# A change to a kernel

A Trainium2 kernel in Tile. Each change is traced through the code before it is run; then its result is given, and at the end why.

## The inputs

From the reference program:

~~~python
D_MODEL = 1024
BATCH = 1
SEQ = 128
DEPTH = 2
DEC_BATCH = 1
DEC_SEQ = 512
PAST_LEN = 256
GRID_W = 64
HEAD_DIM = 64
MIX_WIDTH = D_MODEL
DIFF_WIDTH = MIX_WIDTH // 2
GQA_WIDTH = MIX_WIDTH - DIFF_WIDTH
DIFF_HEADS = DIFF_WIDTH // (2 * HEAD_DIM)
GQA_Q_HEADS = GQA_WIDTH // HEAD_DIM
GQA_KV_HEADS = 2
GQA_REP = GQA_Q_HEADS // GQA_KV_HEADS
DIFF_QK_COLS = 2 * DIFF_HEADS * HEAD_DIM
DIFF_V_COLS = DIFF_HEADS * 2 * HEAD_DIM
GQA_Q_COLS = GQA_Q_HEADS * HEAD_DIM
GQA_KV_COLS = GQA_KV_HEADS * HEAD_DIM
IN_COLS = 2 * DIFF_QK_COLS + DIFF_V_COLS + GQA_Q_COLS + 2 * GQA_KV_COLS
IN_SPLITS = (DIFF_QK_COLS,
             2 * DIFF_QK_COLS,
             2 * DIFF_QK_COLS + DIFF_V_COLS,
             2 * DIFF_QK_COLS + DIFF_V_COLS + GQA_Q_COLS,
             2 * DIFF_QK_COLS + DIFF_V_COLS + GQA_Q_COLS + GQA_KV_COLS)
FFN_HIDDEN = ((8 * D_MODEL + 3 * 256 - 1) // (3 * 256)) * 256
Q_BLOCK = 128
ROPE_THETA = 10000.0
EPS = 1e-6
~~~

The reference program's inputs, by name, type and shape:

~~~text
x_prompt: float32 [1, 128, 1024]
x_sample: float32 [1, 512, 1024]
cache_diff_k: float32 [1, 2, 256, 4, 2, 64]
cache_diff_v: float32 [1, 2, 256, 4, 128]
cache_gqa_k: float32 [1, 2, 256, 2, 64]
cache_gqa_v: float32 [1, 2, 256, 2, 64]
c: float32 [1, 1024]
c_ctx: float32 [1024]
w_mod: float32 [2, 1024, 6144]
b_mod: float32 [2, 6144]
norm_attn: float32 [2, 1024]
w_in: float32 [2, 1024, 2304]
q_norm_a: float32 [2, 64]
k_norm_a: float32 [2, 64]
lambda_q1: float32 [2, 64]
lambda_k1: float32 [2, 64]
lambda_q2: float32 [2, 64]
lambda_k2: float32 [2, 64]
subln: float32 [2, 128]
q_norm_b: float32 [2, 64]
k_norm_b: float32 [2, 64]
w_out: float32 [2, 1024, 1024]
norm_ffn: float32 [2, 1024]
w_gate_up: float32 [2, 1024, 5632]
w_down: float32 [2, 2816, 1024]
~~~

## The kernel

This version passes the check below. Lines that stand in the diff are not repeated here, as marked.

~~~python
import math
import numpy as np
import concourse.bacc as bacc
import concourse.bass as bass
import concourse.tile as tile
from concourse import mybir
from concourse.bass_utils import run_bass_kernel_spmd
from concourse.masks import make_identity
F32 = mybir.dt.float32
F32R = mybir.dt.float32r
I32 = mybir.dt.int32
AF = mybir.ActivationFunctionType
ALU = mybir.AluOpType
AX = mybir.AxisListType
PSUM = bass.MemoryType.PSUM
P = 128
D = 1024
KC = D // P
DEPTH = 2
SEQ = 128
DEC = 512
NT = SEQ + DEC
NTILE = NT // P
PAST = 256
HID = 2816
GRID_W = 64
HD = 64
EPS = 1e-6
HALF = NT // 2
NKEY = DEC + SEQ + PAST
CTX0 = DEC
OLD0 = DEC + SEQ
PARTS = (8, 8, 6)
class Net:
    def __init__(self, nc, tc, ins, outs, pools):
        self.nc, self.tc, self.ins, self.outs = nc, tc, ins, outs
        self.sb, self.ps = pools
        self.flip = 0
# ... lines 39 to 49 stand in the diff
        if bias is None:
            nc.scalar.activation(hi, src, AF.Copy)
            nc.vector.tensor_tensor(lo, src, hi.bitcast(F32), ALU.subtract)
        else:
            nc.scalar.activation(hi, src, AF.Identity, bias=bias)
            nc.vector.scalar_tensor_tensor(lo, src, bias, hi.bitcast(F32), ALU.add, ALU.subtract)
    def rsqrt(self, out, src, scale, n):
        v = self.nc.vector
        a = self.t([P, 32], "rs_a", bufs=2)[:, :n]
        b = self.t([P, 32], "rs_b", bufs=2)[:, :n]
        c = self.t([P, 32], "rs_c", bufs=2)[:, :n]
        v.tensor_scalar(a, src, scale, EPS, ALU.mult, ALU.add)
        v.tensor_scalar(b.bitcast(I32), a.bitcast(I32), 1, None, ALU.logical_shift_right)
        v.tensor_scalar(c.bitcast(I32), b.bitcast(I32), -1, 0x5F3759DF, ALU.mult, ALU.add)
        for i in range(3):
            v.scalar_tensor_tensor(b, c, -0.5, a, ALU.mult, ALU.mult)
            v.tensor_tensor(b, b, c, ALU.mult)
            v.scalar_tensor_tensor(out if i == 2 else c, b, 1.5, c, ALU.add, ALU.mult)
    def setup(self):
        nc, ins = self.nc, self.ins
        self.ident = self.t([P, P], "ident")
        make_identity(nc, self.ident)
        self.ones = self.t([P, 1], "ones")
        nc.vector.memset(self.ones, 1.0)
        self.rope = self.t([P, 4, 2 * HD], "rope")
        self.rows = []
        for l in range(DEPTH):
            r = self.t([P, P], "rows", bufs=2)
            nc.vector.memset(r, 0.0)
            nc.sync.dma_start(r[0:48], ins["b_mod"][l].rearrange("(r c) -> r c", c=P))
            nc.sync.dma_start(r[48:56], ins["norm_attn"][l].rearrange("(r c) -> r c", c=P))
            nc.sync.dma_start(r[56:64], ins["norm_ffn"][l].rearrange("(r c) -> r c", c=P))
            nc.sync.dma_start(r[64:65], ins["subln"][l:l + 1])
            if l == 0:
                nc.sync.dma_start(r[72:80], ins["c"].rearrange("o (r c) -> (o r) c", c=P))
                nc.sync.dma_start(r[80:88], ins["c_ctx"].rearrange("(r c) -> r c", c=P))
            self.rows.append(r)
        self.vec, self.modT = [], []
        for l in range(DEPTH):
            pt = self.mm()
            nc.tensor.transpose(pt[:, 0:P], self.rows[l], self.ident)
            v = self.t([P, 96], "vec", bufs=2)
            nc.vector.tensor_copy(v, pt[:, 0:96])
            self.vec.append(v)
            self.modT.append(self.t([P, 48, 2], "modT", bufs=2))
        self.cT = self.t([P, KC, 32], "cT")
        nc.vector.memset(self.cT, 0.0)
        nc.scalar.activation(self.cT[:, :, 0], self.vec[0][:, 72:80], AF.Silu)
        nc.scalar.activation(self.cT[:, :, 1], self.vec[0][:, 80:88], AF.Silu)
    def setup_layers(self):
        nc, ins = self.nc, self.ins
        nc.sync.dma_start(self.rope, ins["rope"].rearrange("(t p) d -> p t d", p=P))
        self.gain, self.nlam = [], []
        for l in range(DEPTH):
            g = self.t([P, 4, HD], "gain", bufs=2)
            for i, n in enumerate(("q_norm_a", "k_norm_a", "q_norm_b", "k_norm_b")):
                nc.sync.dma_start(g[:, i], ins[n][l].partition_broadcast(P))
            lv = self.t([P, 4, HD], "P", bufs=3)
            for i, n in enumerate(("lambda_q1", "lambda_q2", "lambda_k1", "lambda_k2")):
                nc.sync.dma_start(lv[:, i], ins[n][l].partition_broadcast(P))
            for i in (0, 2):
                nc.vector.tensor_scalar(g[:, i], g[:, i], HD ** -0.5, None, ALU.mult)
            self.gain.append(g)
            s = self.t([P, 2], "lams", bufs=1)
            nc.vector.tensor_tensor(lv[:, 0:2], lv[:, 0:2], lv[:, 2:4], ALU.mult)
            nc.vector.tensor_reduce(s, lv[:, 0:2], AX.X, ALU.add)
            nc.scalar.activation(s, s, AF.Exp)
            lam = self.t([P, 1], "lam", bufs=2)
            init = 0.8 - 0.6 * math.exp(-0.3 * l)
            nc.vector.scalar_tensor_tensor(lam, s[:, 0:1], init, s[:, 1:2], ALU.add, ALU.subtract)
            self.nlam.append(lam)
            nc.vector.tensor_scalar(self.vec[l][:, 64:65], self.vec[l][:, 64:65], 1.0 - init, None, ALU.mult)
    def load_x(self):
        nc, ins = self.nc, self.ins
        self.xT = [self.t([P, NT], f"x{k}") for k in range(KC)]
        halves = {}
        for h in range(2):
            for t in range(NTILE):
                xt = self.t([P, 512], f"k{h * NTILE + t}")
                src = ins["x_prompt"][0] if t == 0 else ins["x_sample"][0, (t - 1) * P:t * P]
                nc.sync.dma_start(xt, src[:, h * 512:(h + 1) * 512])
# ... lines 131 to 152 stand in the diff
        for i in range(4):
            nc.tensor.transpose(pt[:, i * P:(i + 1) * P], m[:, i * P:(i + 1) * P], self.ident)
        for c in range(2):
            src = pt.rearrange("p (i j c) -> p j i c", i=4, j=4)[:, :, :, c]
# ... lines 157 to 162 stand in the diff
        self.ssq = self.t([P, NT], "PT", bufs=2)
    def stat_add(self, k):
        nc = self.nc
        if k == 0:
            nc.scalar.activation(self.ssq, self.xT[0], AF.Square)
        else:
            sq = self.t([P, NT], "P", bufs=3)
            nc.scalar.activation(sq, self.xT[k], AF.Square)
            nc.vector.tensor_tensor(self.ssq, self.ssq, sq, ALU.add)
    def scale_vec(self, l, which):
        nc = self.nc
        a = self.t([P, KC, 2], "A", bufs=2)
        off = 48 if which == 0 else 56
        mo = 8 if which == 0 else 32
        for c in range(2):
            nc.vector.scalar_tensor_tensor(a[:, :, c], self.modT[l][:, mo:mo + KC, c], 1.0,
                                           self.vec[l][:, off:off + KC], ALU.add, ALU.mult)
        return a
    def norm(self, l, which):
        nc = self.nc
        a = self.scale_vec(l, which)
        sh = 0 if which == 0 else 3
        st = self.mm()
        for t in range(NTILE):
# ... lines 187 to 193 stand in the diff
        hi = [self.t([P, NT], f"hi{k}", F32R) for k in range(KC)]
        lo = [self.t([P, NT], f"lo{k}", F32R) for k in range(KC)]
        segs = ((0, P, 1), (P, HALF, 0), (HALF, NT, 0))
        for s, e, c in segs:
            for k in range(KC):
                tmp = self.t([P, NT], "Q", bufs=6)[:, 0:e - s]
                nc.vector.scalar_tensor_tensor(tmp, self.xT[k][:, s:e], a[:, k, c:c + 1], rb[:, s:e],
                                               ALU.mult, ALU.mult)
                self.split(hi[k][:, s:e], lo[k][:, s:e], tmp, bias=self.m(l, sh, k, c))
        return hi, lo
    def wstream(self):
        ins = self.ins
        specs = []
        def rows(w):
            return lambda c0, n: lambda raw: [(raw[:, :, 0:n], w[:, c0:c0 + n].rearrange("(k p) c -> p k c", p=P))]
        for l in range(DEPTH):
            w = ins["w_in"][l]
            for b in self.blocks:
                c0 = b[1]
                key = ("in", l, c0)
                if b[0] == "qb":
                    r0 = b[2]
                    def load(raw, w=w, r0=r0):
                        out = []
                        for r in range(2):
                            for g in range(2):
                                c = 1536 + g * 256 + (r0 + r) * HD
                                out.append((raw[:, :, (2 * r + g) * HD:(2 * r + g + 1) * HD],
                                            w[:, c:c + HD].rearrange("(k p) c -> p k c", p=P)))
                        return out
                else:
                    load = rows(w)(c0, 256)
                for i in range(2):
                    specs.append((key, KC, load, (slice(4 * i, 4 * i + 4), slice(0, 256)), [4, 256]))
            w = ins["w_out"][l]
            for c0 in range(0, D, 256):
                def load(raw, w=w, c0=c0):
                    out = [(raw[:, 0:4, :], w[0:512, c0:c0 + 256].rearrange("(k p) c -> p k c", p=P))]
                    for g in range(2):
                        out.append((raw[g * 64:(g + 1) * 64, 4:8, :],
                                    w[512 + g * 256:512 + (g + 1) * 256, c0:c0 + 256].rearrange("(r p) c -> p r c", p=HD)))
                    return out
                for i in range(2):
                    specs.append((("out", l, c0), KC, load, (slice(0, KC), slice(i * P, (i + 1) * P)), [KC, P]))
            j0 = 0
            for n in PARTS:
                w = ins["w_gate_up"][l]
                for j in range(j0, j0 + n, 2):
                    for i in range(2):
                        for u in range(2):
                            c0 = u * HID + j * P
                            specs.append((("gu", l, c0), KC, rows(w)(c0, 256),
                                          (slice(0, KC), slice(i * P, (i + 1) * P)), [KC, P]))
                w = ins["w_down"][l][j0 * P:(j0 + n) * P]
                for c0 in range(0, D, 256):
                    for i in range(2):
                        specs.append((("dn", l, j0, c0), n, rows(w)(c0, 256),
                                      (slice(0, n), slice(i * P, (i + 1) * P)), [n, P]))
                j0 += n
        self.specs = specs
        self.raws, self.wt, self.pos, self.prepped, self.loaded = {}, {}, 0, 0, 0
    def w_load(self, upto):
        while self.loaded < min(upto, len(self.specs)):
            key, n, load, sl, shape = self.specs[self.loaded]
            if key not in self.raws:
                raw = self.t([P, 2048], "raw", bufs=2)
                v = raw.rearrange("p (k c) -> p k c", c=256)[:, 0:n]
                for dst, src in load(v):
                    self.nc.sync.dma_start(dst, src)
                self.raws[key] = v
            self.loaded += 1
    def w_prep(self, upto):
        upto = min(upto, len(self.specs))
        while self.prepped < upto:
            i = self.prepped
            self.w_load(i + 1)
            key, n, load, sl, shape = self.specs[i]
            src = self.raws[key][:, sl[0], sl[1]]
            hi = self.t([P, 1024], "whi", F32R, bufs=4).rearrange("p (k c) -> p k c", c=shape[1])[:, 0:shape[0]]
            lo = self.t([P, 1024], "wlo", F32R, bufs=4).rearrange("p (k c) -> p k c", c=shape[1])[:, 0:shape[0]]
            self.split(hi, lo, src)
            self.wt[i] = (hi, lo)
            self.prepped += 1
    def w_next(self, ahead=2):
        i = self.pos
        self.w_prep(i + 1 + ahead)
        self.pos += 1
        return self.wt.pop(i)
    def prod(self, out, pairs):
        n = len(pairs)
        for i, ((lh, ll), (rh, rl)) in enumerate(pairs):
            self.nc.tensor.matmul(out, lhsT=lh, rhs=rh, start=(i == 0), stop=False)
            self.nc.tensor.matmul(out, lhsT=lh, rhs=rl, start=False, stop=False)
            self.nc.tensor.matmul(out, lhsT=ll, rhs=rh, start=False, stop=(i == n - 1))
# ... lines 288 to 347 stand in the diff
        nc.vector.tensor_tensor(v, v, r.unsqueeze(3).broadcast_to([P, NTILE, 2, HD]), ALU.mult)
        f = d.rearrange("p t (h e) -> p (t h) e", e=HD)
        nc.gpsimd.tensor_tensor(f, f, self.gain[l][:, gi:gi + 1].broadcast_to([P, 2 * NTILE, HD]), ALU.mult)
        lat = v[:, 1:NTILE]
        tmp = self.t([P, 4, 2, HD], "PT", bufs=2)
        hh = HD // 2
        cos, sin = self.rope[:, :, 0:HD], self.rope[:, :, HD:2 * HD]
        for a in range(2):
            s = sin[:, :, a * hh:(a + 1) * hh].unsqueeze(2).broadcast_to([P, 4, 2, hh])
            nc.gpsimd.tensor_tensor(tmp[:, :, :, a * hh:(a + 1) * hh], lat[:, :, :, (1 - a) * hh:(2 - a) * hh], s,
                                    ALU.mult)
        nc.vector.tensor_tensor(lat, lat, cos.unsqueeze(2).broadcast_to([P, 4, 2, HD]), ALU.mult)
        nc.vector.tensor_tensor(lat, lat, tmp, ALU.add)
    def load_cache(self, l):
# ... lines 362 to 368 stand in the diff
        nc = self.nc
# ... lines 370 to 379 stand in the diff
        src = ps[:, 0:NKEY]
        nc.scalar.activation(ka[0:64], src[0:64], AF.Copy)
        nc.scalar.activation(kb[64:128], src[64:128], AF.Copy)
        nc.vector.tensor_tensor(ka[64:128], src[0:64], ka[0:64].bitcast(F32), ALU.subtract)
        nc.vector.tensor_tensor(kb[0:64], src[64:128], kb[64:128].bitcast(F32), ALU.subtract)
    def scores(self, Q, j, ks, t):
        nc = self.nc
        Qd, Ql = Q[j], Q[2]
        s = self.S()
# ... lines 389 to 418 stand in the diff
        src = ps[:, 0:NT]
        for j in range(2):
            half = src[64 * j:64 * j + 64]
            nc.scalar.activation(Q[j][64 * j:64 * j + 64], half, AF.Copy)
# ... lines 423 to 466 stand in the diff
        st = self.mm()
        for h in range(4):
            o = self.q[h].rearrange("p t c -> p (t c)")
            sq = self.t([P, NT], "P", bufs=3)
            nc.scalar.activation(sq, o, AF.Square)
            for t in range(NTILE):
                c = h * NTILE + t
                nc.tensor.matmul(st[:, c:c + 1], lhsT=sq[:, t * P:(t + 1) * P], rhs=self.ones, start=True, stop=True)
# ... lines 475 to 482 stand in the diff
                                 start=True, stop=True)
            nc.vector.scalar_tensor_tensor(o, o, self.vec[l][:, 64:65], rb[:, 0:NT], ALU.mult, ALU.mult)
            self.split(hi[h], lo[h], o)
    def residual(self, l, act, which, n, last):
        nc = self.nc
        hi, lo = act
        if last:
            self.stat_begin()
        for mb in range(KC):
            w = self.w_next()
            s, a0, a1 = self.acc2()
            for out, c in ((a0, 0), (a1, HALF)):
                self.prod(out, [((w[0][:, k], w[1][:, k]), (hi[k][:, c:c + HALF], lo[k][:, c:c + HALF]))
                                for k in range(n)])
            x = self.xT[mb]
            for b, e, c, src in ((0, P, 1, a0[:, 0:P]), (P, HALF, 0, a0[:, P:HALF]), (HALF, NT, 0, a1)):
                nc.vector.scalar_tensor_tensor(x[:, b:e], src, self.m(l, which, mb, c), x[:, b:e], ALU.mult, ALU.add)
            if last:
                self.stat_add(mb)
    def ffn(self, l, h):
        nc = self.nc
        hi, lo = h
        for pi, n in enumerate(PARTS):
            ahi = [None] * n
            alo = [None] * n
            for j in range(n):
                wg = self.w_next()
                g, g0, g1 = self.acc2()
                for out, c in ((g0, 0), (g1, HALF)):
                    self.prod(out, [((wg[0][:, k], wg[1][:, k]), (hi[k][:, c:c + HALF], lo[k][:, c:c + HALF]))
                                    for k in range(KC)])
                sg = self.t([P, 2, HALF], "P", bufs=3)
                nc.scalar.activation(sg, g.rearrange("p (t c) -> p t c", c=512)[:, :, 0:HALF], AF.Silu)
                wu = self.w_next()
                u, u0, u1 = self.acc2()
                for out, c in ((u0, 0), (u1, HALF)):
                    self.prod(out, [((wu[0][:, k], wu[1][:, k]), (hi[k][:, c:c + HALF], lo[k][:, c:c + HALF]))
                                    for k in range(KC)])
                nc.vector.tensor_tensor(sg, u.rearrange("p (t c) -> p t c", c=512)[:, :, 0:HALF], sg, ALU.mult)
                ahi[j] = self.t([P, NT], f"k{j}", F32R)
                alo[j] = self.t([P, NT], f"q{j}", F32R)
                self.split(ahi[j], alo[j], sg.rearrange("p t c -> p (t c)"))
            self.residual(l, (ahi, alo), 5, n, pi == len(PARTS) - 1 and l < DEPTH - 1)
# ... lines 526 to 532 stand in the diff
            src = ps[:, 0:NT].rearrange("p (t c) -> p t c", c=P)
            if k % 2:
                nc.vector.tensor_copy(o, src)
            else:
                nc.scalar.copy(o, src)
            nc.sync.dma_start(self.outs["yp"][0][:, k * P:(k + 1) * P], o[:, 0])
            nc.sync.dma_start(self.outs["ys"][0][:, k * P:(k + 1) * P].rearrange("(t p) c -> p t c", p=P), o[:, 1:])
    def run(self):
# ... lines 541 to 567 stand in the diff
        "subln", "q_norm_b", "k_norm_b", "w_out", "norm_ffn", "w_gate_up", "w_down")
_OUTS = (("yp", (1, SEQ, D)), ("ys", (1, DEC, D)), ("dk", (1, DEPTH, SEQ, 4, 2, HD)), ("dv", (1, DEPTH, SEQ, 4, 2 * HD)),
         ("gk", (1, DEPTH, SEQ, 2, HD)), ("gv", (1, DEPTH, SEQ, 2, HD)))
def rope_table():
    t = np.arange(DEC)
    freqs = np.float32(10000.0) ** (-np.arange(0, HD // 2, 2, dtype=np.float32) / np.float32(HD // 2))
    row = (t // GRID_W).astype(np.float32)[:, None] * freqs
    col = (t % GRID_W).astype(np.float32)[:, None] * freqs
    ang = np.concatenate([row, col], axis=-1).astype(np.float32)
    c, s = np.cos(ang), np.sin(ang)
    return np.ascontiguousarray(np.concatenate([c, c, -s, s], axis=-1).astype(np.float32))
def kernel(**inputs):
    nc = bacc.Bacc("TRN2", target_bir_lowering=False, num_devices=1, dynamic_dma_scratch_size=1024)
    arrays, ins, outs = {}, {}, {}
    for name in _INS + ("rope",):
        a = rope_table() if name == "rope" else np.ascontiguousarray(inputs[name])
        arrays["in_" + name] = a
        ins[name] = nc.dram_tensor("in_" + name, a.shape, mybir.dt.from_np(a.dtype), kind="ExternalInput").ap()
    for name, shape in _OUTS:
        outs[name] = nc.dram_tensor("out_" + name, shape, F32, kind="ExternalOutput").ap()
    with tile.TileContext(nc) as tc:
        with tc.tile_pool(name="sb", bufs=1) as sb, tc.tile_pool(name="ps", bufs=1, space=PSUM) as ps:
            Net(nc, tc, ins, outs, (sb, ps)).run()
    r = run_bass_kernel_spmd(nc, [arrays], core_ids=[0])
    got = r.results[0]
    return tuple(got["out_" + name] for name, _ in _OUTS)
~~~

## The check

Each version is built for the chip and then run in the instruction-level simulator with its race detector on. The run must end, and the outputs must be finite and agree with the reference within bounds. A version can fail by a data race, a semaphore race, a deadlock, NaN or inf, wrong values, a read of memory that it has not written, or a refusal by the build. The simulator fills memory that was never written with NaN and refuses most reads of bytes that still belong to an earlier tile. Tile gives a tile its slot at its first write; tiles of one tag take their slots in the order in which the code first writes them, while other ready work may be reordered; a deadlock over slots is found when the kernel is built.

## Change 1, to the kernel above

~~~diff
--- before.py
+++ after.py
@@ -39,11 +39,16 @@
     def t(self, shape, tag, dt=F32, bufs=1):
         return self.sb.tile(shape, dt, tag=tag, name=tag, bufs=bufs)
     def S(self):
-        return self.ps.tile([P, 1024], F32, tag="S", name="S", bufs=3)
+        return self.ps.tile([P, 1024], F32, tag="S", name="S", bufs=2)
+    def T(self):
+        return self.ps.tile([P, 1024], F32, tag="T", name="T", bufs=1)
+    def ST(self):
+        self.flip = (self.flip + 1) % 3
+        return self.S() if self.flip else self.T()
     def mm(self):
         return self.ps.tile([P, 512], F32, tag="mm", name="mm", bufs=2)
     def acc2(self):
-        s = self.S()
+        s = self.ST()
         return s, s[:, 0:HALF], s[:, 512:512 + HALF]
     def split(self, hi, lo, src, bias=None):
         nc = self.nc
@@ -131,22 +136,34 @@
                 halves[h, t] = xt
         self.stat_begin()
         for k in range(KC):
-            ps = self.S()
+            ps = self.ST()
             for t in range(NTILE):
                 nc.tensor.transpose(ps[:, t * P:(t + 1) * P], halves[k // 4, t][:, (k % 4) * P:(k % 4 + 1) * P],
                                     self.ident)
             nc.vector.tensor_copy(self.xT[k], ps[:, 0:NT])
             self.stat_add(k)
-    def mod(self, l, g):
+    def mod(self, l, g, wide):
         nc = self.nc
         w = self.ins["w_mod"]
         acc = self.mm()
         for k in range(KC):
-            raw = self.t([P, 2048], "raw", bufs=2)
-            nc.sync.dma_start(raw, w[l, k * P:(k + 1) * P, g * 2048:(g + 1) * 2048])
+            src = w[l, k * P:(k + 1) * P, g * 2048:(g + 1) * 2048]
+            if wide and k % 2:
+                parts = [self.t([P, 1024], tag, bufs=4) for tag in ("whi", "wlo")]
+            else:
+                raw = self.t([P, 2048], "raw", bufs=2)
+                parts = [raw[:, 0:1024], raw[:, 1024:2048]]
+            if wide and k % 2:
+                for i in range(2):
+                    nc.sync.dma_start(parts[i], src[:, i * 1024:(i + 1) * 1024])
+            else:
+                nc.sync.dma_start(raw, src)
             for j in range(4):
-                nc.tensor.matmul(acc[32 * j:32 * j + 32, :], lhsT=self.cT[:, k, :], rhs=raw[:, j * 512:(j + 1) * 512],
+                nc.tensor.matmul(acc[32 * j:32 * j + 32, :], lhsT=self.cT[:, k, :],
+                                 rhs=parts[j // 2][:, (j % 2) * 512:(j % 2 + 1) * 512],
                                  start=(k == 0), stop=(k == KC - 1), tile_position=(0, 32 * j))
+            if k < KC - 1:
+                yield
         m = self.t([P, 512], "P", bufs=3)
         nc.vector.tensor_copy(m, acc)
         pt = self.mm()
@@ -157,6 +174,7 @@
             dst = self.modT[l][:, 16 * g:16 * g + 16, c].rearrange("p (j i) -> p j i", i=4)
             bias = self.vec[l][:, 16 * g:16 * g + 16].rearrange("p (j i) -> p j i", i=4)
             nc.vector.tensor_tensor(dst, src, bias, ALU.add)
+        yield
     def m(self, l, which, k, c):
         return self.modT[l][:, which * KC + k, c:c + 1]
     def stat_begin(self):
@@ -187,7 +205,7 @@
             nc.tensor.matmul(st[:, t:t + 1], lhsT=self.ssq[:, t * P:(t + 1) * P], rhs=self.ones, start=True, stop=True)
         r = self.t([P, NTILE], "rstd", bufs=2)
         self.rsqrt(r, st[:, 0:NTILE], 1.0 / D, NTILE)
-        rb = self.S()
+        rb = self.T()
         for t in range(NTILE):
             nc.tensor.matmul(rb[:, t * P:(t + 1) * P], lhsT=r[:, t:t + 1].broadcast_to([P, P]), rhs=self.ident,
                              start=True, stop=True)
@@ -288,60 +306,79 @@
     blocks = (("ka", 512, 0), ("ka", 768, 2), ("kv", 2048, 4), ("va", 1024, 0), ("va", 1280, 256),
               ("qa", 0, 0), ("qa", 256, 2), ("qb", 1536, 0), ("qb", 1792, 2))
     def project(self, l, h):
+        self.load_cache(l)
+        post, late = None, []
+        for i, block in enumerate(self.blocks):
+            done = self.project_block(l, h, block, i == len(self.blocks) - 1)
+            if post:
+                self.project_post(l, late, *post)
+            post = done
+        self.project_post(l, late, *post)
+        for f in late:
+            f()
+    def project_block(self, l, h, block, final):
+        nc = self.nc
+        hi, lo = h
+        kind, c0, arg = block
+        w = [self.w_next(0 if final else 2), self.w_next(0 if final else 2)]
+        dst = []
+        if kind in ("qa", "qb"):
+            pr0 = arg if kind == "qa" else arg + 4
+            dst = [self.t([P, NTILE, P], f"q{pr0 + i}") for i in range(2)]
+            self.q.update({pr0 + i: dst[i] for i in range(2)})
+        elif kind == "ka":
+            dst = [self.t([P, NTILE, P], "Q", bufs=6) for i in range(2)]
+        elif kind == "kv":
+            dst = [self.t([P, NTILE, P], "Q", bufs=6)]
+        nh = 2 * len(dst)
+        ss = self.t([P, NTILE * 4], "ss", bufs=2)[:, 0:NTILE * nh] if nh else None
+        for t0, nt in ((0, 2), (2, 2), (4, 1)):
+            ps = self.S() if nt == 2 else self.mm()
+            for i in range(nt):
+                tt = (t0 + i) * P
+                self.prod(ps[:, i * 512:i * 512 + 256],
+                          [((hi[k][:, tt:tt + P], lo[k][:, tt:tt + P]),
+                            (w[k // 4][0][:, k % 4], w[k // 4][1][:, k % 4])) for k in range(KC)])
+            pv = ps.rearrange("p (t c) -> p t c", c=512)[:, 0:nt]
+            if kind == "va":
+                nc.scalar.activation(self.V[:, t0:t0 + nt, arg:arg + 256], pv[:, :, 0:256], AF.Copy)
+                continue
+            for i, d in enumerate(dst):
+                nc.scalar.activation(d[:, t0:t0 + nt, :], pv[:, :, i * P:(i + 1) * P], AF.Copy)
+            if kind == "kv":
+                nc.scalar.activation(self.V[:, t0:t0 + nt, 512:640], pv[:, :, P:2 * P], AF.Copy)
+            sq = self.t([P, 2, 256], "P", bufs=3)[:, 0:nt, 0:nh * HD]
+            nc.scalar.activation(sq, pv[:, :, 0:nh * HD], AF.Square)
+            nc.vector.tensor_reduce(ss.rearrange("p (t h) -> p t h", t=NTILE)[:, t0:t0 + nt],
+                                    sq.rearrange("p t (h d) -> p t h d", d=HD), AX.X, ALU.add)
+        return kind, arg, dst, ss
+    def project_post(self, l, late, kind, arg, dst, ss):
         nc, outs = self.nc, self.outs
-        hi, lo = h
-        self.load_cache(l)
-        for kind, c0, arg in self.blocks:
-            w = [self.w_next(), self.w_next()]
-            if kind in ("qa", "qb"):
-                pr0 = arg if kind == "qa" else arg + 4
-                dst = [self.t([P, NTILE, P], f"q{pr0 + i}") for i in range(2)]
-                self.q.update({pr0 + i: dst[i] for i in range(2)})
-            elif kind == "ka":
-                dst = [self.t([P, NTILE, P], "Q", bufs=6) for i in range(2)]
+        for f in late:
+            f()
+        late.clear()
+        if kind == "va":
+            if arg:
+                late.append(lambda: nc.sync.dma_start(outs["dv"][0, l].rearrange("s h d -> s (h d)"),
+                                                      self.V[:, 0, 0:512]))
+            return
+        nh = 2 * len(dst)
+        r = self.t([P, NTILE * 4], "rq", bufs=2)[:, 0:NTILE * nh]
+        self.rsqrt(r, ss, 1.0 / HD, NTILE * nh)
+        r = r.rearrange("p (t h) -> p t h", t=NTILE)
+        gi = {"qa": 0, "ka": 1, "qb": 2, "kv": 3}[kind]
+        for i, d in enumerate(dst):
+            self.finish_heads(l, d, r[:, :, 2 * i:2 * i + 2], gi)
+            pr = arg + i
+            if kind == "ka":
+                late.append(lambda d=d, pr=pr: nc.sync.dma_start(
+                    outs["dk"][0, l, :, pr].rearrange("s c d -> s (c d)"), d[:, 0]))
             elif kind == "kv":
-                dst = [self.t([P, NTILE, P], "Q", bufs=6)]
-            nh = 0 if kind == "va" else 2 * len(dst)
-            ns = NTILE * max(nh, 1)
-            ss = self.t([P, NTILE * 4], "ss", bufs=2)[:, 0:ns]
-            ssv = ss.rearrange("p (t h) -> p t h", t=NTILE)
-            for t0, nt in ((0, 2), (2, 2), (4, 1)):
-                ps = self.S()
-                for i in range(nt):
-                    tt = (t0 + i) * P
-                    self.prod(ps[:, i * 512:i * 512 + 256],
-                              [((hi[k][:, tt:tt + P], lo[k][:, tt:tt + P]),
-                                (w[k // 4][0][:, k % 4], w[k // 4][1][:, k % 4])) for k in range(KC)])
-                pv = ps.rearrange("p (t c) -> p t c", c=512)[:, 0:nt]
-                if kind == "va":
-                    nc.scalar.activation(self.V[:, t0:t0 + nt, arg:arg + 256], pv[:, :, 0:256], AF.Copy)
-                    continue
-                for i, d in enumerate(dst):
-                    nc.scalar.activation(d[:, t0:t0 + nt, :], pv[:, :, i * P:(i + 1) * P], AF.Copy)
-                if kind == "kv":
-                    nc.scalar.activation(self.V[:, t0:t0 + nt, 512:640], pv[:, :, P:2 * P], AF.Copy)
-                sq = self.t([P, 2, 256], "P", bufs=3)[:, 0:nt, 0:nh * HD]
-                nc.scalar.activation(sq, pv[:, :, 0:nh * HD], AF.Square)
-                nc.vector.tensor_reduce(ssv[:, t0:t0 + nt], sq.rearrange("p t (h d) -> p t h d", d=HD),
-                                        AX.X, ALU.add)
-            if kind == "va":
-                if arg:
-                    nc.sync.dma_start(outs["dv"][0, l].rearrange("s h d -> s (h d)"), self.V[:, 0, 0:512])
-                continue
-            r = self.t([P, NTILE * 4], "rq", bufs=2)[:, 0:ns]
-            self.rsqrt(r, ss, 1.0 / HD, ns)
-            r = r.rearrange("p (t h) -> p t h", t=NTILE)
-            gi = {"qa": 0, "ka": 1, "qb": 2, "kv": 3}[kind]
-            for i, d in enumerate(dst):
-                self.finish_heads(l, d, r[:, :, 2 * i:2 * i + 2], gi)
-                if kind in ("ka", "kv"):
-                    pr = arg + i
-                    if kind == "ka":
-                        nc.sync.dma_start(outs["dk"][0, l, :, pr].rearrange("s c d -> s (c d)"), d[:, 0])
-                    else:
-                        nc.sync.dma_start(outs["gk"][0, l].rearrange("s h d -> s (h d)"), d[:, 0])
-                        nc.sync.dma_start(outs["gv"][0, l].rearrange("s h d -> s (h d)"), self.V[:, 0, 512:640])
-                    self.stack_keys(l, pr, d)
+                late.append(lambda d=d: nc.sync.dma_start(outs["gk"][0, l].rearrange("s h d -> s (h d)"), d[:, 0]))
+                late.append(lambda: nc.sync.dma_start(outs["gv"][0, l].rearrange("s h d -> s (h d)"),
+                                                      self.V[:, 0, 512:640]))
+            if kind in ("ka", "kv"):
+                self.stack_keys(l, pr, d)
     def finish_heads(self, l, d, r, gi):
         nc = self.nc
         v = d.rearrange("p t (h e) -> p t h e", e=HD)
@@ -362,7 +399,12 @@
         nc, ins = self.nc, self.ins
         self.q = {}
         self.V = self.t([P, NTILE + 2, 640], "V")
-        self.ks = {}
+        self.ks, self.ck = {}, {}
+        for pr in range(5):
+            ck = self.t([P, 2, P], f"q{pr + 3}")
+            old = ins["cache_diff_k"][0, l, :, pr] if pr < 4 else ins["cache_gqa_k"][0, l]
+            nc.sync.dma_start(ck, old.rearrange("(t p) a d -> p t (a d)", p=P))
+            self.ck[pr] = ck
         nc.sync.dma_start(self.V[:, NTILE:, 0:512], ins["cache_diff_v"][0, l].rearrange("(t p) h d -> p t (h d)", p=P))
         nc.sync.dma_start(self.V[:, NTILE:, 512:640], ins["cache_gqa_v"][0, l].rearrange("(t p) h d -> p t (h d)", p=P))
     def stack_keys(self, l, pr, d):
@@ -370,10 +412,8 @@
         ka = self.t([P, NKEY], f"k{2 * pr}", F32R)
         kb = self.t([P, NKEY], f"k{2 * pr + 1}", F32R)
         self.ks[pr] = (ka, kb)
-        ck = self.t([P, 2, P], "ck", bufs=2)
-        old = self.ins["cache_diff_k"][0, l, :, pr] if pr < 4 else self.ins["cache_gqa_k"][0, l]
-        nc.sync.dma_start(ck, old.rearrange("(t p) a d -> p t (a d)", p=P))
-        ps = self.S()
+        ck = self.ck[pr]
+        ps = self.T()
         tiles = [d[:, t] for t in range(1, NTILE)] + [d[:, 0]] + [ck[:, t] for t in range(2)]
         for i, src in enumerate(tiles):
             nc.tensor.transpose(ps[:, i * P:(i + 1) * P], src, self.ident)
@@ -389,30 +429,22 @@
         n = P if t == 0 else DEC + PAST
         cols = slice(t * P, (t + 1) * P)
         regs = ((0, P, CTX0),) if t == 0 else ((0, DEC, 0), (DEC, DEC + PAST, OLD0))
+        kk = ks[j]
         for a, b, k0 in regs:
-            kk = ks[j]
             nc.tensor.matmul(s[:, a:b], lhsT=Qd[:, cols], rhs=kk[:, k0:k0 + b - a], start=True, stop=False)
             nc.tensor.matmul(s[:, a:b], lhsT=Ql[64 * j:64 * j + 64, cols], rhs=kk[64 * j:64 * j + 64, k0:k0 + b - a],
                              start=False, stop=True)
         mx = self.t([P, 1], "mx", bufs=4)
         nc.vector.tensor_reduce(mx, s[:, 0:n], AX.X, ALU.max, negate=True)
-        p = self.t([P, DEC + PAST], "P", bufs=3)[:, 0:n]
+        p = self.t([P, 1024], "whi", bufs=4)[:, 0:n]
         den = self.t([P, 1], "den", bufs=4)
         nc.scalar.activation(p, s[:, 0:n], AF.Exp, bias=mx, accum_out=den)
         r = self.t([P, 1], "rden", bufs=4)
         nc.vector.reciprocal(r, den)
-        return p, r, n
-    def flip_weights(self, p, n):
-        nc = self.nc
-        ps = self.S()
-        for i in range(n // P):
-            nc.tensor.transpose(ps[:, i * P:(i + 1) * P], p[:, i * P:(i + 1) * P], self.ident)
-        pt = self.t([P, DEC + PAST], "PT", bufs=2)[:, 0:n]
-        nc.scalar.activation(pt, ps[:, 0:n], AF.Copy)
-        return pt
+        return p, r
     def stack_queries(self, pr):
         nc = self.nc
-        ps = self.S()
+        ps = self.T()
         for t in range(NTILE):
             nc.tensor.transpose(ps[:, t * P:(t + 1) * P], self.q[pr][:, t], self.ident)
         Q = [self.t([P, NT], "Q", F32R, bufs=6) for _ in range(3)]
@@ -423,44 +455,80 @@
             nc.scalar.activation(Q[j][64 - 64 * j:128 - 64 * j], half, AF.Copy)
             nc.vector.tensor_tensor(Q[2][64 * j:64 * j + 64], half, Q[j][64 * j:64 * j + 64].bitcast(F32), ALU.subtract)
         return Q
-    def attend(self, l, pr, mix):
+    def weights(self, l, isA, num):
+        nc = self.nc
+        (p0, r0), (p1, r1) = num
+        if isA:
+            nc.gpsimd.tensor_scalar(p1, p1, r1, self.nlam[l], ALU.mult, ALU.mult)
+            nc.vector.scalar_tensor_tensor(p0, p0, r0, p1, ALU.mult, ALU.subtract)
+            return [p0]
+        nc.gpsimd.tensor_scalar(p0, p0, r0, 1.0, ALU.mult, ALU.mult)
+        nc.gpsimd.tensor_scalar(p1, p1, r1, 1.0, ALU.mult, ALU.mult)
+        return [p0, p1]
+    def mix_values(self, l, pr, t, num, mix):
         nc = self.nc
         isA = pr < 4
-        Q = self.stack_queries(pr)
-        ks = self.ks[pr if isA else 4]
-        o = None
-        for t in (1, 2, 3, 4, 0):
-            vi = [0] if t == 0 else list(range(1, NTILE + 2))
-            p0, r0, n = self.scores(Q, 0, ks, t)
-            p1, r1, n = self.scores(Q, 1, ks, t)
-            if t in (0, 1):
-                o = self.mm()
-            oc = slice(0, P) if t == 0 else slice((t - 1) * P, t * P)
+        vi = [0] if t == 0 else list(range(1, NTILE + 2))
+        n = len(vi) * P
+        pts = []
+        for j, p in enumerate(self.weights(l, isA, num)):
+            if t or not j:
+                ps = self.T()
+            c0 = 0 if t else j * P
+            for i in range(len(vi)):
+                nc.tensor.transpose(ps[:, c0 + i * P:c0 + (i + 1) * P], p[:, i * P:(i + 1) * P], self.ident)
+            pt = self.t([P, 1024], "wlo", bufs=4)[:, 0:n]
+            nc.scalar.activation(pt, ps[:, c0:c0 + n], AF.Copy)
+            pts.append(pt)
+        if t == 1:
+            self.o = self.mm()
+        o = self.o[:, (t - 1) * P:t * P] if t else ps[:, 512:512 + P]
+        for i, v in enumerate(vi):
+            first, last = i == 0, i == len(vi) - 1
             if isA:
-                nc.gpsimd.tensor_scalar(p1, p1, r1, self.nlam[l], ALU.mult, ALU.mult)
-                nc.vector.scalar_tensor_tensor(p0, p0, r0, p1, ALU.mult, ALU.subtract)
-                pt = self.flip_weights(p0, n)
-                for i, v in enumerate(vi):
-                    nc.tensor.matmul(o[:, oc], lhsT=self.V[:, v, pr * P:(pr + 1) * P], rhs=pt[:, i * P:(i + 1) * P],
-                                     start=(i == 0), stop=(i == len(vi) - 1))
+                nc.tensor.matmul(o, lhsT=self.V[:, v, pr * P:(pr + 1) * P], rhs=pts[0][:, i * P:(i + 1) * P],
+                                 start=first, stop=last)
             else:
-                nc.gpsimd.tensor_scalar(p0, p0, r0, 1.0, ALU.mult, ALU.mult)
-                nc.gpsimd.tensor_scalar(p1, p1, r1, 1.0, ALU.mult, ALU.mult)
-                pts = [self.flip_weights(p0, n), self.flip_weights(p1, n)]
-                for i, v in enumerate(vi):
-                    for j in range(2):
-                        nc.tensor.matmul(o[64 * j:64 * j + 64, oc], lhsT=self.V[:, v, 512 + 64 * j:576 + 64 * j],
-                                         rhs=pts[j][:, i * P:(i + 1) * P],
-                                         start=(i == 0), stop=(i == len(vi) - 1), tile_position=(0, 64 * j))
-            if t in (0, 4):
-                cols = slice(0, P) if t == 0 else slice(P, NT)
-                src = o[:, 0:P] if t == 0 else o
-                if isA:
-                    od = self.q[pr].rearrange("p t c -> p (t c)")
-                    nc.vector.tensor_copy(od[:, cols], src)
-                else:
-                    hi, lo = mix
-                    self.split(hi[pr][:, cols], lo[pr][:, cols], src)
+                for j in range(2):
+                    nc.tensor.matmul(o[64 * j:64 * j + 64], lhsT=self.V[:, v, 512 + 64 * j:576 + 64 * j],
+                                     rhs=pts[j][:, i * P:(i + 1) * P], start=first, stop=last,
+                                     tile_position=(0, 64 * j))
+        if t in (0, 4):
+            cols = slice(P, NT) if t else slice(0, P)
+            src = self.o if t else o
+            if isA:
+                nc.vector.tensor_copy(self.q[pr].rearrange("p t c -> p (t c)")[:, cols], src)
+            else:
+                self.split(mix[0][pr][:, cols], mix[1][pr][:, cols], src)
+    def attention(self, l):
+        mix = ([self.t([P, NT], f"hi{k}", F32R) for k in range(KC)],
+               [self.t([P, NT], f"lo{k}", F32R) for k in range(KC)])
+        units = [(pr, t) for pr in range(8) for t in (1, 2, 3, 4, 0)]
+        side = [self.mod(l, 1, False), self.mod(l, 2, False)]
+        if l + 1 < DEPTH:
+            side.append(self.mod(l + 1, 0, False))
+        norm = self.subln(l, mix)
+        Q = {0: self.stack_queries(0)}
+        queue = []
+        for u, (pr, t) in enumerate(units):
+            ks = self.ks[pr if pr < 4 else 4]
+            queue.append((pr, t, [self.scores(Q[pr], j, ks, t) for j in range(2)]))
+            if t == 3 and pr < 7:
+                Q[pr + 1] = self.stack_queries(pr + 1)
+            if len(queue) > 1:
+                a, b, num = queue.pop(0)
+                self.mix_values(l, a, b, num, mix)
+            if u >= 21:
+                next(norm, None)
+            while side:
+                if next(side[0], self) is not self:
+                    break
+                side.pop(0)
+            if not side and u > 32:
+                self.w_load(self.pos + 4)
+        a, b, num = queue.pop(0)
+        self.mix_values(l, a, b, num, mix)
+        return mix
     def subln(self, l, mix):
         nc = self.nc
         hi, lo = mix
@@ -475,8 +543,9 @@
         r = self.t([P, 4 * NTILE], "rsub", bufs=1)
         self.rsqrt(r, st[:, 0:4 * NTILE], 1.0 / P, 4 * NTILE)
         for h in range(4):
+            yield
             o = self.q[h].rearrange("p t c -> p (t c)")
-            rb = self.S()
+            rb = self.T()
             for t in range(NTILE):
                 c = h * NTILE + t
                 nc.tensor.matmul(rb[:, t * P:(t + 1) * P], lhsT=r[:, c:c + 1].broadcast_to([P, P]), rhs=self.ident,
@@ -526,7 +595,7 @@
     def store(self):
         nc = self.nc
         for k in range(KC):
-            ps = self.S()
+            ps = self.ST()
             for t in range(NTILE):
                 nc.tensor.transpose(ps[:, t * P:(t + 1) * P], self.xT[k][:, t * P:(t + 1) * P], self.ident)
             o = self.t([P, NTILE, P], "Q", bufs=6)
@@ -541,27 +610,15 @@
         self.wstream()
         self.setup()
         self.load_x()
-        self.mod(0, 0)
+        for _ in self.mod(0, 0, True):
+            pass
         self.setup_layers()
         for l in range(DEPTH):
             self.w_prep(self.pos + 2)
-            h = self.norm(l, 0)
-            self.project(l, h)
-            mix = ([self.t([P, NT], f"hi{k}", F32R) for k in range(KC)],
-                   [self.t([P, NT], f"lo{k}", F32R) for k in range(KC)])
-            for pr in range(8):
-                self.attend(l, pr, mix)
-                if pr == 0:
-                    self.mod(l, 1)
-                elif pr == 2:
-                    self.mod(l, 2)
-                elif pr == 4:
-                    self.subln(l, mix)
-                    if l + 1 < DEPTH:
-                        self.mod(l + 1, 0)
+            self.project(l, self.norm(l, 0))
+            mix = self.attention(l)
             self.residual(l, mix, 2, KC, True)
-            h = self.norm(l, 1)
-            self.ffn(l, h)
+            self.ffn(l, self.norm(l, 1))
         self.store()
 _INS = ("x_prompt", "x_sample", "cache_diff_k", "cache_diff_v", "cache_gqa_k", "cache_gqa_v", "c", "c_ctx", "w_mod",
         "b_mod", "norm_attn", "w_in", "q_norm_a", "k_norm_a", "lambda_q1", "lambda_k1", "lambda_q2", "lambda_k2",
~~~

### Trace

1. The diff, in order.
   - `S` drops to 2 buffers; new `T` has 1 and `ST` alternates the two. `acc2`, `load_x` and `store` use `ST`.
   - `mod` becomes a generator. Its `acc` (tag "mm") stays open across yields, and in the wide form odd k loads into "whi"/"wlo".
   - `norm`'s `rb` moves to `T`.
   - `project` is split into block and post; the third token group uses `mm()`. Output DMAs are delayed in `late`.
   - `load_cache` preloads `ck` into tags q3..q7; `stack_keys` reads them and uses `T`.
   - `scores` puts `p` in "whi"; `mix_values` puts `pt` in "wlo", transposes through `T`, and holds `self.o` in "mm".
   - `attention` interleaves units, the `mod` generators and the `subln` generator. `subln` yields before each head and uses `T`.
   - `run` follows the new calls.

2. PSUM space. `S` is 2 x 4096 bytes = 4 banks, `T` is 2 banks, "mm" is 2 x 2048 bytes = 2 banks. The total is 8 banks, which the Trainium skill's PSUM page gives as the whole memory. No refusal for space.

3. `project_block` with nt = 1: `ps = self.mm()` is [P, 512], product columns 0:256, and the rearrange with c=512 gives one t. The shapes fit, and `pv[:, :, P:2 * P]` ends at 256.

4. Weight slots in `project`. `w_next(2)` called twice on i and i+1 prepares up to i+3, hence 4 "whi" tiles for 4 buffers. The block before the last has prepared the last block's two pieces; the last block uses ahead 0. After project no weight remains prepared, so do `p` tiles fit in "whi"? Two units times two `p` gives 4. Unit u+1's scores wait for the release by `mix_values` of unit u-1, which comes earlier in the code. Closed.

5. `ck` in q3..q7. Are these overwritten before `stack_keys` reads them? The "qa" block with arg 2 writes q2, q3, and its first write comes after the posts of both "ka" blocks. `ck[4]`, in q7, is read in kv's post, which runs after the first "va" block, while q7 is rewritten only by the last "qb". The old readers come earlier in code than the new writers, so the slots can pass on.

6. Wide `mod`: `parts[j // 2][:, (j % 2) * 512:...]` covers columns 0..2047 for j = 0..3, as the two DMAs write them. All bytes are written before being read. The four column tiles go to four separate quadrants of `acc`, each with its own start flag.

7. Now the generators' timing in layer 0, where `side` holds A = mod(0,1), B = mod(0,2), C = mod(1,0). Each `next` runs one k; yields come after k = 0..6, and one after the tail of k = 7, so eight per generator. A runs in u = 0..7. At u = 8 the exhausted A returns the default `self`, is popped, and B's k = 0 runs. B covers 8..15 and C covers 16..23. C's `acc` is first written at u = 16 and is read by `tensor_copy(m, acc)` at u = 23.

8. "mm" at the early units: at u = 7, `acc` A and o of pr 1 are live. The tail copies `acc` to `m` and then writes `pt`, which takes the slot `acc` gave up. "P" is free there, since `scores` no longer uses it. No stall at u = 7, nor at u = 15 by the same count.

9. "mm" at u = 21. The queue pops unit u-1 = 20, which is (pr 4, t 1). `if t == 1: self.o = self.mm()` gives o4 a slot; o3 was released after unit 18, handled at u = 19. Live are C's `acc` (since 16) and o4, so both slots are taken. The same trip then runs `next(norm, None)` for the first time, and `subln` begins with `st = self.mm()`. Can `st`, a third tile, get a slot? It must wait for C's `acc` or for o4; "mm" first writes keep code order, and both precede `st`. Other ready work may still move ahead, so both release paths need following.

10. Path one, release of C's `acc`. The remaining matmuls k = 5..7 need only `raw` and can run. The release needs `nc.vector.tensor_copy(m, acc)` with `m = self.t([P, 512], "P", bufs=3)`. Which "P" tiles come before `m` in the code? `subln` at u = 21 writes four: `sq = self.t([P, NT], "P", bufs=3)` for h = 0..3. sq0, sq1 and sq2 take all three slots. sq3 needs sq0 released, and sq0's readers are `nc.tensor.matmul(st[:, c:c + 1], lhsT=sq[...]`, which write `st`. They cannot start without a slot for `st`. `m` stands after sq3 in the tag's order, so `m` never gets a slot and `acc` is never copied.

11. Path two, release of o4. Its last reader is the split after t = 4, at u = 24, preceded by transposes for t = 2, 3, 4. Those use `T`, one buffer. At u = 22 `mix_values` (4, 2) takes `T` and can finish. Then the second `next(norm)` runs `rb = self.T()` for h = 0, whose matmuls use `lhsT=r[:, c:c + 1]`. `r` comes from `self.rsqrt(r, st[:, 0:4 * NTILE], ...)`, which needs `st`. At u = 23 `mix_values` (4, 3) calls `self.T()` after that `rb`, so its first write waits behind it. Hence o4 cannot finish.

12. Does anything break either loop? `scores` of later units uses `S` and "whi" and writes neither "mm" nor "P". Freeing more `S` changes nothing. Each release of an "mm" slot leads back to `st`: acc → m → sq3 → sq0 → st, and o4 → T → rb → r → st. The order in which tiles of a tag are first written is fixed, so reordering ready work does not escape it.

13. Remaining places: layer 1 has only A and B, done by u = 15, so there `st` would share "mm" with one live o and proceed. GpSimd's new or moved `tensor_scalar` operands `p0`, `p1`, `r0`, `r1` lie in SBUF, legal since GpSimd cannot access PSUM.

14. Ranking: no data race or illegal operand was found in the printed lines. The slot cycle at u = 21..23 of layer 0 is certain on every schedule that keeps tag order, and it would be met while the schedule is being built. The forecast is a deadlock over "mm", "P" and `T`.

Verdict before the run: it deadlocks (chance of passing: 4 in 100).

### Result

The version deadlocked.

~~~text
DeadlockException: Deadlock detected!
Tile V_8894 (needed by I-8905, InstDMACopy from kernel.py::408) is waiting for a slot of tag 'V' (without tag= or offset=, a tile's tag is its name) of pool 'sb' (bufs=1); all of that tag's slots are held by V_462.
Tile P_3196 (needed by I-3197, InstActivation from kernel.py::539) is waiting for a slot of tag 'P' (without tag= or offset=, a tile's tag is its name) of pool 'sb' (bufs=3); all of that tag's slots are held by P_3175, P_3182, P_3189.
Tile mm_3174 (needed by I-3177, InstMatmult from kernel.py::542) is waiting for a slot of tag 'mm' (without tag= or offset=, a tile's tag is its name) of pool 'ps' (bufs=2); all of that tag's slots are held by mm_2919, mm_3161.
Tile whi_3396 (needed by I-3398, InstActivation from kernel.py::441) is waiting for a slot of tag 'whi' (without tag= or offset=, a tile's tag is its name) of pool 'sb' (bufs=4); all of that tag's slots are held by whi_3232, whi_3244, whi_3318, whi_3330.
Tile raw_4419 (needed by I-4420, InstDMACopy from kernel.py::280) is waiting for a slot of tag 'raw' (without tag= or offset=, a tile's tag is its name) of pool 'sb' (bufs=2); all of that tag's slots are held by raw_3959, raw_3963.
Tile S_3454 (needed by I-3455, InstMatmult from kernel.py::434) is waiting for a slot of tag 'S' (without tag= or offset=, a tile's tag is its name) of pool 'ps' (bufs=2); all of that tag's slots are held by S_3391, S_3401.
If the tiles on a line above must be live at the same time, raise bufs= for their tag or give some of them another tag.
  line 645, in kernel: with tile.TileContext(nc) as tc:
~~~

## Trying a fix

Steps 9 to 12 found it. mm_3174 is `st`; mm_2919 and mm_3161 are the third `mod`'s `acc` and `self.o` of pr 4; P_3196 is the fourth `sq`, behind P_3175, P_3182 and P_3189. The repair must start `subln` only after `side` is empty.

~~~diff
--- before.py
+++ after.py
@@ -519,5 +519,5 @@
                 a, b, num = queue.pop(0)
                 self.mix_values(l, a, b, num, mix)
-            if u >= 21:
+            if u >= 21 and not side:
                 next(norm, None)
             while side:
~~~

In layer 0 the third generator copies its `acc` at u = 23 and is popped at u = 24, so `subln` starts at u = 25, after `self.o` of pr 4 is read; `st` then gets a slot. Its five steps end at u = 29, before 39. Layer 1 still starts at 21 with one other "mm" tile live. No space is added. The remaining risk is a later fault that the deadlock hid. Chance of passing: 87 in 100.

The patched version passed the check.

The pass confirms that starting `subln` at u = 25 in layer 0 lets every tile get a slot; the patched version was not run on a chip. The patch cures the fault and gives up `subln`'s overlap with the third `mod`. "must start `subln` only after `side` is empty" is too strong: by the code, `if u >= 24:` would also do, while `side` still holds the exhausted generator.

## Why change 1 failed

The deciding rule is the fixed order of first writes within a tag, from the check's description; the buffer counts come from the code. Before the change, `attend` of pr 4 had read its last `o` before `subln` began, and `mod(l + 1, 0)` was called only after `subln` had returned. No "mm" tile stayed open across the start of another routine that takes an "mm" tile.

On a chip. The build stops while the instructions are being ordered, so no program exists and nothing reaches a chip.

The trace in hindsight. The forecast of a deadlock was right. Steps 9 to 11 decided it: the third "mm" tile at u = 21, with both release paths leading back to it.

One detail in step 8 is false: "nor at u = 15 by the same count". At u = 7 two "mm" tiles are live, but at u = 15 only `acc` is, since the o of pr 2 was released after unit 13, handled at u = 14. The conclusion of no stall there stands. In step 1, "alternates" is inexact: `ST` takes `S` twice for each `T`.

The message has no `T` line, so the second path's route through `T` rests on the code and the order rule. Step 13's claim that layer 1 would proceed is borne out by the patched version, in which layer 1 still starts `subln` at u = 21 with `st` in "mm".

To carry over. When a loop is split into interleaved generators, count at each trip the live tiles of every shared tag. For a tile without a slot, follow each holder's release through the fixed first-write order of every tag it needs; the build deadlocks if every such path leads back to that tile.
